# A change to a kernel

A Trainium2 kernel in raw Bass. Each change is traced through the code before it is run; then its result is given, and at the end why.

## The inputs

From the reference program:

~~~python
D_MODEL = 1024
BATCH = 1
SEQ = 256
DEPTH = 1
D_MIX = D_MODEL
HEAD_DIM = 64
D_RWKV = D_MIX // 2
D_NSA = D_MIX - D_RWKV
RWKV_HEADS = D_RWKV // HEAD_DIM
NSA_Q_HEADS = D_NSA // HEAD_DIM
NSA_KV_HEADS = 2
NSA_GROUP = NSA_Q_HEADS // NSA_KV_HEADS
D_KV = NSA_KV_HEADS * HEAD_DIM
LORA_W = 64
LORA_A = 64
LORA_G = 128
RWKV_SIZES = (D_RWKV, D_RWKV, D_RWKV, LORA_W, LORA_A, LORA_G)
N_RWKV_COLS = sum(RWKV_SIZES)
CMP_BLOCK = 32
CMP_STRIDE = 16
CMP_HIDDEN = 256
SEL_BLOCK = 64
SEL_TOPK = 16
WINDOW = 512
Q_BLOCK = 128
NSA_SIZES = (D_NSA, D_KV, D_KV, D_KV, D_KV, D_KV, D_KV, 3 * NSA_Q_HEADS)
N_NSA_COLS = sum(NSA_SIZES)
N_IN = N_RWKV_COLS + N_NSA_COLS
D_FF = -(-8 * D_MODEL // (3 * 256)) * 256
NORM_EPS = 1e-6
GN_EPS = 64e-5
NEG = -1e30
BIG = 1e30
DEPTH_2 = 2
EPS = 1e-6
BLOCK_Q = 128
D_FF_2 = 2816
GLA_HEADS = 4
GLA_DK = 64
GLA_DV = 128
GLA_GATE_RANK = 16
GLA_GATE_NORMALIZER = 16.0
GLA_CHUNK = 64
FOX_HEADS = 8
FOX_DH = 64
DSA_HEADS = 16
DSA_DH = 64
def setup_inputs(seed=0):
    out = dict(first_inputs(seed))
    for name, value in second_inputs(seed + 1).items():
        if name != "x":
            out[name + "_2"] = value
    return out
def setup_inputs(seed=0):
    import zlib
    import numpy as np
    out = dict(_drawn_inputs(seed))
    spreads = {}
    factors = {'rwkv_k_k': 2.725,
     'rwkv_lnx_w': 2.933,
     'rwkv_lnx_b': 4.095,
     'nsa_pe_k': 5.528,
     'gla_b_gate_2': 5.475,
     'gla_norm_g_2': 3.893,
     'mla_kv_norm_g_2': 8.0,
     'final_norm_g_2': 2.73}
    for name, (base, spread) in spreads.items():
        noise = np.random.default_rng([zlib.crc32(name.encode()), seed]).standard_normal(out[name].shape)
        drawn = base * np.exp(spread * noise) if base else spread * noise
        out[name] = __import__('jax').numpy.asarray(drawn.astype(out[name].dtype))
    for name, factor in factors.items():
        out[name] = (out[name] * factor).astype(out[name].dtype)
    return out
~~~

## The kernel

This version passes the check below. Parts that the changes do not touch are left out, as marked.

~~~python
from contextlib import ExitStack
import numpy as np
import concourse.bass as bass
from concourse import mybir
F32 = mybir.dt.float32
F32R = mybir.dt.float32r
U8 = mybir.dt.uint8
ALU = mybir.AluOpType
ACT = mybir.ActivationFunctionType
AX = mybir.AxisListType
P = 128
T, D = 256, 1024
TT, KC = T // P, D // P
F = 2816
FC = F // P
HD = 64
# ... lines 17 to 45 left out
            + [("tok", 0), ("tok", 1), ("gate", 0)])
EVEN_ITEMS = ([("small", 0)] + [("col", b) for b in range(4)] + [("gz", 0), ("gz", 1)]
              + [("tok", t, n) for n in range(3) for t in range(TT)] + [("col", b) for b in range(12, 24)])
GLA_AFTER = {("col", 12): 0, ("col", 13): 1, ("col", 14): 2}
FOX_FROM = 15
ODD_ITEMS = ([("ki", 0), ("small", 0)] + [("ckv", t) for t in range(TT)] + [("qi", j) for j in range(4)]
             + [("q", 0), ("q", 1)] + [("kh", j) for j in range(4)] + [("q", 2), ("q", 3)]
             + [("vh", t, n) for t in range(TT) for n in range(2)]
             + [it for j in range(4, 8) for it in (("q", j), ("kh", j))])
DSA_STEPS = {4: (0, 1, 2, 3), 5: (4, 5, 6, 7), 6: (8, 9, 10, 11), 7: (12, 13)}
DSA_LATER = 14
FIRST = COL["reverse"][0]
RWKV_UNITS = 16
QUADS = RWKV_UNITS // 4
LAST_LEVEL = (LEVELS - 2) * QUADS
HALF_FROM = 3 * QUADS
def build(nc, x_in, wstream, gains, consts_in, masks_in, scratch, out):
    ctx = ExitStack()
    with ctx:
        at = {}
        def sb(name, shape, dt=F32):
            at[name] = nc.sbuf_base
            return ctx.enter_context(nc.sbuf_tensor(name, shape, dt))
        def over(name, shape, under, skip=0):
# ... lines 70 to 76 stand in the diff
                 "A_read P_ps P_ev dM_ps M_ready MT_ps Mt_ready rhs_ps rhs_ev sa_ps sa_ev y_ps s_ps y_ev s_ev var_ready "
                 "grs_ready yn_ready ynT_ps ynT_ev cmp_z cmp_h cmp_row cmp_hT cmp_hact cmp_kv cmp_ready "
                 "gates_ready gates_ps gate_tok S_ps max_ready p_ready pT_ps npT_ev pT_ev0 pT_ev1 o_ps o_ready oT_ps gk_ab gk_cs "
                 "gla_k go_ready f_ps gla_ready c_ss c_rs c_n c_ps c_ev w_ps w_ev dbias_ready idx_ps idx_relu idx_acc sel_ready t5_ps t5_sb t5_out "
                 "t5_in stored").split()
        s = {n: ctx.enter_context(nc.semaphore(n)) for n in names}
        x = sb("x", [P, TT, D])
        xn = sb("xn", [P, TT, D])
        uT = sb("uT", [P, KC, T])
        yT = sb("yT", [P, KC, T])
        inh = sb("inh", [P, KC * 3 * P])
        gb = inh[:, 0:2 * D].rearrange("p (a b) -> p a b", b=D)
        sb("gate_r", [P, 2 * KC * 24])
        ring = sb("ring", [P, RING, SLOT])
        ffb = sb("ffb", [P, 4, T])
        cst = sb("cst", [P, NCONST])
        msk = sb("msk", [P, MASKS], U8)
        small = sb("small", [P, 256])
        WK = 20480
        wk = sb("wk", [P, WK])
        ps = [ctx.enter_context(nc.psum_tensor(f"ps{i}", [P, 512], F32)) for i in range(8)]
        def C(name, lo=0, hi=None):
            o, n = COL[name]
            return cst[:, o + lo:o + (n if hi is None else hi)]
        def W(off, *shape):
            n = int(np.prod(shape))
            a = wk[:, off:off + n]
            if len(shape) == 2:
                a = a.rearrange("p (a b) -> p a b", b=shape[1])
            if len(shape) == 3:
                a = a.rearrange("p (a b c) -> p a b c", b=shape[1], c=shape[2])
            return a
        ident = C("ident")
        w_gu = over("w_gu", [P, 2, 2, 2 * D], "wk")
        w_dn = over("w_dn", [P, 2, 2, D], "wk", 8 * D)
        h_r = over("h_r", [P, 2, 2, T], "ffb")
        ring_r = over("ring_r", [P, RING, SLOT], "ring")
        w_h = {"even": [over(f"even_h{i}", [P, KC, 3 * P], "wk", o) for i, o in enumerate((17408, 9728))],
               "in": [over("in_h", [P, KC, 3 * P], "inh")] * 2,
               "odd": [over(f"odd_h{i}", [P, KC, 3 * P], "wk", o) for i, o in enumerate((4096, 9216))]}
        w_gate = [over(f"gate_w{i}", [P, KC * 24], "gate_r", KC * 24 * i) for i in range(2)]
        w_osmall = [over(f"odd_small{i}", [P, KC * 8], "gate_r", KC * 8 * i) for i in range(2)]
        w_small = [over(f"even_small{i}", [P, KC * 40], "wk", 14336 + KC * 40 * i) for i in range(2)]
        wo_h = [over(f"out_h{i}", [P, SLOT], "wk", o) for i, o in enumerate((13312, 17408, 10240))]
# ... lines 121 to 130 stand in the diff
            return small[:, 24 + c:25 + c] if n == 3 else C("gain_c", KC * n + c, KC * n + c + 1)
        den, nmax, rden = small[:, 160:176], small[:, 12:16], small[:, 16:24]
        pr, pk, pv = W(0, 4, T), W(1024, 4, T), W(2048, 4, T)
        gg, kk, kp = W(3072, 4, T), W(4096, 4, T), W(1024, 4, T)
        sgm, agm = xn[:, 0, :].rearrange("p (a b) -> p a b", b=T), xn[:, 1, :].rearrange("p (a b) -> p a b", b=T)
        ytok = W(5120, TT, 512)
        tmp = W(5120, 4, T)
        arT = W(6144, 4, TT, 2 * P)
        bT, kT_ = W(8192, 4, TT * P), W(9216, 4, TT * P)
        AA4 = [W(10240, 4, 512), W(12288, 4, 512), xn[:].rearrange("p t (u n) -> p (t u) n", n=512),
               uT[:].rearrange("p (u c) n -> p u (c n)", u=4)]
        E1, E2, E3, cs = W(10240, 4, T), W(11264, 4, T), W(12288, 4, T), W(13312, 4, T)
        Mm, Mt = W(14336, RWKV_UNITS, P), W(0, RWKV_UNITS, P)
        raw = W(14336, 4, 257)
        Pb = W(16384, 2, 512)
        csp = W(16384, 4, T)
        lora = W(17408, 2, T)
        td = W(17920, T)
        tg = W(18176, T)
        hrow = W(17408, 2, T)
        qT = W(18432, 4, T)
        ksT, kwT = W(19456, 2, T), W(19968, 2, T)
        vtok = [W(17920, 512), W(5632, 512)]
        A_PAIRS = {("tok", 0): 0, ("tok", 1): 1, ("gate", 0): 2}
# ... lines 155 to 168 left out
        obr = gb[:, 1, 0:512].rearrange("p (h n) -> p h n", h=8)
        onsa = gb[:, 0, :].rearrange("p (t n) -> p t n", t=TT)
# ... lines 171 to 180 left out
        def att_units(kind):
            units = []
            for t in range(TT):
                K, tk = P * (t + 1), slice(t * P, (t + 1) * P)
                if kind == "nsa":
                    for b in range(3):
                        for h in range(8):
                            g, slope = h // 4, 2.0 ** -(h + 1)
                            u = dict(q=qT[:, h % 4, tk], scale=slope)
# ... lines 190 to 197 left out
                if kind == "fox":
                    for h in range(8):
                        units.insert(2 * h + t, dict(
                            q=fqT[:, h // 2, tk], k=fkT[h // 4][:, h // 2 % 2, h % 2, 0:K], K=K, scale=1.0,
                            v=[evtok[:, kt, 512 + h * HD:512 + (h + 1) * HD] for kt in range(t + 1)],
                            dist=fbias[t][:, h, :]))
                if kind == "dsa":
                    for h in range(16):
                        units.append(dict(q=oqT[:, h // 2, tk], k=khT[h % 2][:, h // 2, 0:K], K=K, scale=1.0,
# ... lines 207 to 217 left out
        fbias = [W(3072, 8, P), xn[:].rearrange("p t (c n) -> p (t c) n", n=T)]
# ... lines 219 to 227 left out
        fPp = inh[:, 2 * D:2 * D + 3 * T].rearrange("p (a n) -> p a n", a=3)
        fPT = [inh[:, 3 * T:4 * T], inh[:, 2 * D + 3 * T:2 * D + 4 * T]]
        oqT = W(0, 8, T)
        khT = [W(2048, 8, T), xn[:].rearrange("p t (c n) -> p (t c) n", n=T)]
# ... lines 232 to 248 left out
        for n, it in enumerate(EVEN_ITEMS):
# ... lines 250 to 253 left out
        for n, it in enumerate(ODD_ITEMS):
# ... lines 255 to 266 left out
        for k, items in (("in", IN_ITEMS), ("even", EVEN_ITEMS), ("odd", ODD_ITEMS)):
            for n in range(len(items)):
                late = n - {"in": len(items), "even": EVEN_ITEMS.index(("col", 12)), "odd": ODD_ITEMS.index(("q", 4))}[k]
                bank = 4 + (late % 3 if late >= 0 else (IB[k] + n) % 4)
                BANK_BEFORE.append(max([q + 1 for q, o in enumerate(ITEM_BANK) if o == bank], default=0))
# ... lines 272 to 281 left out
        TN = {n: i for i, n in enumerate([0, 1, 3, 4, 5, 6, 7, 8])}
# ... lines 283 to 287 left out
        SUM = {1: 0, 2: 1, 3: 1, 4: 2, 5: 3, 6: 4, 7: 5, 8: 6, 9: 7}
        SQ_PARTS = {n: 3 if n in (0, 4, 7, 9) else 2 for n in range(10)}
        SQ0 = {n: sum(SQ_PARTS[m] for m in range(n)) for n in range(10)}
        PARTS = [(t, half) for t in range(TT) for half in range(2)]
# ... lines 292 to 298 left out
        def _(sp):
# ... lines 300 to 316 left out
            for t in range(TT):
                for half in range(2):
                    sp.wait_ge(s[("out0_ready", "out1_ready")[t]], half + 1)
# ... lines 320 to 325 left out
        def _(pe):
# ... lines 327 to 330 left out
            def x_T(n, t, c0, c1):
                for c in range(c0, c1):
                    last = pe.transpose(xT_at(n, t, c), x[:, t, c * P:(c + 1) * P], ident)
                last.then_inc(s["xT_ps"], 1)
            def first_T(n, half):
                if n in (4, 7, 9):
                    return
                pe.wait_ge(s["x_done"], 4 * SUM[n] + half + 1)
                x_T(n, 0, 4 * half, 4 * half + 4)
            def norm_T(n):
                if n in (0, 4, 7):
                    for t in range(TT):
                        pe.wait_ge(s["diag_ready"], 2 * TN[n] + t + 1)
                        for c in range(KC):
                            last = mm(xT_at(n, t, c), x[:, t, c * P:(c + 1) * P], diag[:, t, :])
                            if c % 4 == 3 or t and c % 2:
                                last.then_inc(s["xT_ps"], 1)
                else:
                    for half in range(2):
                        pe.wait_ge(s["x_done"], 4 * SUM[n] + 2 + half + 1)
# ... lines 351 to 362 left out
            def gate_up(j, between=None):
                for m in range(2):
                    if m and between:
                        between()
                    for k in range(KC):
                        for n, (a, b) in enumerate(PASSES):
# ... lines 369 to 371 left out
                    last.then_inc(s[("gu_gate", "gu_ps")[m]], 1)
            def first_gate_up(norm):
# ... lines 374 to 379 left out
                for m in range(2):
# ... lines 381 to 385 left out
                    last.then_inc(s[("gu_gate", "gu_ps")[m]], 1)
            def spread_rstd(norm):
# ... lines 388 to 390 left out
                last.then_inc(s["bc_ps"], 1)
                if norm == 1:
                    mm(ps[1][0:16, 0:384], C("t5")[0:32, :], C("t5_onehot")[0:32, :]).then_inc(s["t5_ps"], 1)
            def down_part(j, t, half, start, stop):
                for n, (a, b) in enumerate(PASSES):
# ... lines 396 to 398 left out
            def down(j, start):
                for t, half in PARTS:
                    last = down_part(j, t, half, start, False)
                last.then_inc(s["down_done"], 1)
            def ffn(f, norm):
                q = FC * f
                def step(c, r=0):
                    pe.wait_ge(s["lo_a"], r + (q + c + 1))
                    if q + c >= 2:
                        pe.wait_ge(s["h_ready"], r + (q + c - 1))
# ... lines 409 to 412 left out
                    if 0 < c < FC - 1:
                        pe.wait_ge(s["lo_b"], r + (q + c))
                        pe.wait_ge(s["h_ready"], r + (q + c))
# ... lines 416 to 426 left out
                pe.wait_ge(s["lo_b"], q + FC - 1)
                pe.wait_ge(s["h_ready"], q + FC - 1)
                for t, half in PARTS[0:3]:
                    down_part(FC - 2, t, half, False, False)
                pe.wait_ge(s["lo_b"], q + FC)
                pe.wait_ge(s["h_ready"], q + FC)
                for t, half in PARTS[0:3]:
                    down_part(FC - 1, t, half, False, True).then_inc(s["acc_done"], 1)
                first_T(n, 0)
                down_part(FC - 2, 1, 1, False, False).then_inc(s["down_done"], 1)
                first_T(n, 1)
                down_part(FC - 1, 1, 1, False, True).then_inc(s["down_done"], 1)
# ... lines 439 to 461 left out
            def out_proj(o, b):
# ... lines 463 to 465 left out
                def part(c, t, half):
                    f = c % 3 * D + half * 512
                    for m, (a, p) in enumerate(PASSES):
# ... lines 469 to 485 left out
                for c in range(2 if o == 0 else 0, KC):
# ... lines 487 to 493 left out
                    for t, half in PARTS[0:3]:
                        last = part(c, t, half)
                        if c == KC - 1:
                            last.then_inc(s["acc_done"], 1)
# ... lines 498 to 515 left out
            def parts(kind, blk):
                pe.wait_ge(s["lo_blk"], PB[kind] + blk + 1)
                i = (BASE[kind_slot(kind)] + blk // 3) % RING
                return w_h[kind][blk // 3 % 2], ring_r[:, i, :].rearrange("p (k f) -> p k f", k=KC)
            def col_split(kind, bank, blk, norm=None, between={}):
# ... lines 521 to 526 left out
                for k in range(KC):
                    if k in between:
                        between[k]()
                    for n, (a, b) in enumerate(PASSES):
# ... lines 531 to 533 left out
            def tok_split(kind, bank, blk, t, lo, hi):
                w = parts(kind, blk)
                for k in range(KC):
                    for n, (a, b) in enumerate(PASSES):
                        last = mm(bank[:, 0:hi - lo], uT_r[b][:, k, t * P:(t + 1) * P], w[a][:, k, lo:hi],
# ... lines 539 to 543 left out
            def w_in():
                b = BASE["w_in"]
                for n, it in enumerate(IN_ITEMS):
# ... lines 547 to 558 left out
                    else:
                        pe.wait_ge(s["gate_lo"], 1)
                        for k in range(KC):
                            for m, (a, p) in enumerate(PASSES):
# ... lines 563 to 587 left out
            def rwkv_A(p):
                t, c, k = p // 4, p % 4, p // 2
                tk = slice(t * P, (t + 1) * P)
# ... lines 591 to 596 left out
                rows_ = [slice(HD * h, HD * (h + 1)) for h in range(2)]
                for h, r in enumerate(rows_):
                    mm(ps[h][:, 0:256], bT[r, c, tk], arT[r, c, t, :])
                for h, r in enumerate(rows_):
# ... lines 601 to 603 left out
                for h, r in enumerate(rows_):
                    mm(ps[2 + h][:, p % 2 * P:(p % 2 + 1) * P], arT[r, c, t, 0:P], bT[r, c, tk]
                       ).then_inc(s["Mm_ps"], 1)
            def rwkv():
# ... lines 608 to 650 left out
                for t in range(TT):
# ... lines 652 to 682 left out
                    for c in range(4):
# ... lines 684 to 686 left out
                        for h in (2 * c, 2 * c + 1):
                            A, oh, hs = AA4[2 * t + h // 4], o[:, h % 2 * HD:(h % 2 + 1) * HD], slice(h * HD, (h + 1) * HD)
                            mm(oh, A[:, h % 4, 128:256], SA[:, hs], not t, False)
                            last = mm(oh, A[:, h % 4, 384:512], vtok[t][:, hs], False, True)
# ... lines 691 to 833 left out
            def even_in():
                b = BASE["even_in"]
                for n, it in enumerate(EVEN_ITEMS):
# ... lines 837 to 869 left out
            def gla_A(t):
                tk = slice(t * P, (t + 1) * P)
# ... lines 872 to 875 left out
            def gla_y(t):
                tk = slice(t * P, (t + 1) * P)
# ... lines 878 to 905 left out
            def odd_in():
# ... lines 907 to 916 left out
                for n, it in enumerate(ODD_ITEMS):
# ... lines 918 to 924 left out
                    elif it[0] == "q":
# ... lines 926 to 928 left out
                        else:
                            steps = {2 + 2 * i: (lambda st=st: dsa(st)) for i, st in enumerate(DSA_STEPS[it[1]][:-1])}
# ... lines 931 to 933 left out
                    elif it[0] == "small":
                        pe.wait_ge(s["small_lo"], 2)
                        for k in range(KC):
                            for m, (a, p) in enumerate(PASSES):
# ... lines 938 to 987 left out
            ffn(1, 3)
            norm_T(4)
            even_in()
            gla_T(0)
            gla_T(1)
            fox(len(UN["fox"]) + 2)
            out_proj(1, BASE["even_out"])
            ffn(2, 5)
            norm_T(6)
            ffn(3, 6)
            norm_T(7)
            odd_in()
            out_proj(2, BASE["odd_out"])
            ffn(4, 8)
        @block.scalar
        def _(act):
            cnt = {}
            def A(ins, name="a_step", n=1):
                cnt[name] = cnt.get(name, 0) + n
                ins.then_inc(s[name], n)
                act.wait_ge(s[name], cnt[name])
            def squares(n):
                parts = [(0, 0, D), (1, 0, 512), (1, 512, D)] if SQ_PARTS[n] == 3 else [(0, 0, D), (1, 0, D)]
                for i, (t, lo, hi) in enumerate(parts):
# ... lines 1012 to 1021 stand in the diff
                    if c % 4 == 0 or t and c % 2 == 0:
                        act.wait_ge(s["xT_ps"], 6 * TN[n] + (2 + c // 2 if t else c // 4) + 1)
                    act.mul(uT_r[0][:, c, t * P:(t + 1) * P], xT_at(n, t, c), gain_c(n, c)).then_inc(s["uT_hi"], 1)
            def norm(n):
                if n in (0, 4, 7):
                    squares(n)
                    split_hi(n, 0)
                    if n == 0:
                        hi_block("in", 0)
                    split_hi(n, 1)
                    for blk in range(1, LOOK[PROJ_OF[n]]):
                        hi_block(PROJ_OF[n], blk)
                else:
                    if n == 3:
                        act.wait_ge(s["g23_ready"], 1)
                    for t in range(TT):
                        split_hi(n, t)
                    if n == 1:
                        for i in range(2):
                            act.dma_start(gb[:, i, :], gains[:, i * D:(i + 1) * D]).then_inc(s[f"gain{i}"], 16)
                    if n == 3:
                        squares(2)
                    else:
                        squares(n)
            def hi_block(kind, blk):
# ... lines 1047 to 1049 left out
                act.copy(w_h[kind][blk // 3 % 2][:, :, f:f + P],
                         slot(i).rearrange("p (k f) -> p k f", k=KC)[:, :, f:f + P]).then_inc(s["hi_blk"], 1)
# ... lines 1052 to 1055 left out
            def hi_a(f, c, r=0, rr=0):
                q, i = FC * f, BASE[f"ffn{f}"] + c
                act.wait_ge(s[f"land{i % RING}"], rr + 16 * (i // RING + 1))
                if q + c >= 2:
                    act.wait_ge(s["gu_ps"], r + (q + c - 1))
                act.copy(w_gu[:, c % 2, 0, :], slot(i)[:, 0:2 * D]).then_inc(s["hi_a"], 1)
            def hi_b(f, c, r=0):
                q, i = FC * f, BASE[f"ffn{f}"] + c
                if q + c >= 2:
                    act.wait_ge(s["down_done"], r + (q + c - 1))
                act.copy(w_dn[:, c % 2, 0, :], slot(i)[:, 2 * D:3 * D]).then_inc(s["hi_b"], 1)
            def ffn(f, norm):
                q = FC * f
                def step(c, r=0, rr=0):
                    act.wait_ge(s["gs_ready"], r + (q + c + 1))
                    act.activation(sg[:, c % 2, :], sg[:, c % 2, :], ACT.Silu).then_inc(s["silu_ready"], 1)
                    if c + 2 < FC:
                        hi_a(f, c + 2, r, rr)
                    elif f in NEXT_FFN:
                        hi_a(NEXT_FFN[f], c + 2 - FC)
# ... lines 1076 to 1078 left out
                    elif f == 3 and c == FC - 1:
                        act.wait_ge(s["gu_ps"], q + FC)
                        hi_block("odd", 0)
                        act.copy(w_osmall[0][:, :], C("odd_small")).then_inc(s["small_hi"], 1)
                    if c + 1 < FC:
                        hi_b(f, c + 1, r)
                hi_b(f, 0)
                if norm == 3:
                    squares(3)
                act.wait_ge(s["bc_ps"], f + 1)
                act.copy(bc[:], ps[0][:, 0:T]).then_inc(s["bc_ready"], 1)
# ... lines 1090 to 1100 left out
            def w_in():
                for n, it in enumerate(IN_ITEMS):
# ... lines 1103 to 1133 left out
                    elif name == "col" and j in (20, 21):
                        for g in range(2):
                            r = slice(g * HD, (g + 1) * HD)
# ... lines 1137 to 1156 left out
            def decays(c):
                for t in range(TT):
                    tk = slice(t * P, (t + 1) * P)
                    i = 2 * c + t
                    for o, src, sc, b0 in ((E1, cs, -DECAY, 32), (E2, cs, DECAY, 40), (E3, csp, -DECAY, 32)):
                        act.activation(o[:, c, tk], src[:, c, tk], ACT.Exp, scale=sc,
                                       bias=small[:, b0 + i:b0 + i + 1]).then_inc(s["e_ready"], 1)
                if c == 3:
                    act.activation(small[:, 48:52], small[:, 52:56], ACT.Exp, scale=-DECAY).then_inc(s["e_ready"], 1)
# ... lines 1166 to 1205 left out
            def nsa(i):
                units = UN["nsa"]
                n = len(units)
                if 1 <= i < n + 1:
# ... lines 1210 to 1215 left out
                    act.activation(nPp[:, u % 3, 0:a["K"]], nSS[:, u % 3, 0:a["K"]], ACT.Exp, scale=-1.0,
                                   bias=nmax[:, u % 4:u % 4 + 1],
                                   accum_out=den[:, u % 16:u % 16 + 1]).then_inc(s["p_ready"], 1)
# ... lines 1219 to 1257 left out
            def w_hi(o, b, c):
# ... lines 1259 to 1262 left out
                f = c % 3 * D
                act.copy(wo_h[o][:, f:f + D], slot(i)[:, f:f + D]).then_inc(s["wo_hi"], 1)
            def out_proj(o, b):
# ... lines 1266 to 1273 left out
                for c in range(3, KC):
# ... lines 1275 to 1277 left out
                    if c >= 6:
                        hi_a(FFN_AFTER_OUT[o], c - 6)
            def fox(i):
                units, b = UN["fox"], UB["fox"]
                n = len(units)
                if 1 <= i < n + 1:
# ... lines 1284 to 1287 left out
                    act.activation(fPp[:, u % 3, 0:a["K"]], fSS[:, u % 3, 0:a["K"]], ACT.Exp, scale=-1.0,
                                   bias=nmax[:, u % 4:u % 4 + 1],
                                   accum_out=den[:, u % 16:u % 16 + 1]).then_inc(s["p_ready"], 1)
# ... lines 1291 to 1296 left out
            def dsa(i):
                units, b = UN["dsa"], UB["dsa"]
                n = len(units)
                if 1 <= i < n + 1:
# ... lines 1301 to 1306 left out
                    act.activation(fPp[:, u % 3, 0:a["K"]], fSS[:, u % 3, 0:a["K"]], ACT.Exp, scale=-1.0,
                                   bias=nmax[:, u % 4:u % 4 + 1],
                                   accum_out=den[:, u % 16:u % 16 + 1]).then_inc(s["p_ready"], 1)
# ... lines 1310 to 1315 left out
            def even_in():
                for n, it in enumerate(EVEN_ITEMS):
# ... lines 1318 to 1332 left out
                    elif it[0] == "col":
# ... lines 1334 to 1342 left out
                        else:
                            if j == 13:
                                act.wait_ge(s["pads_ready"], 5)
                            for g in range(2):
                                r = slice(g * HD, (g + 1) * HD)
                                A(act.copy(fkT[(j - 12) // 4][r, (j - 12) // 2 % 2, g, :], bank[r, :]),
                                  "item_ev" if g else "a_step")
                    else:
                        _, t, w = it
                        lo, nn = (0, 256) if w == 0 else (256 + 384 * (w - 1), 384)
                        A(act.copy(evtok[:, t, lo:lo + nn], bk[:, 0:nn]), "item_ev")
# ... lines 1354 to 1365 left out
            def log_gates():
                A(act.activation(gab, gz, ACT.Abs))
                A(act.activation(fab[0:8, :], fz[0:8, :], ACT.Abs))
                A(act.activation(gab, gab, ACT.Exp, scale=-1.0))
                A(act.activation(fab[0:8, :], fab[0:8, :], ACT.Exp, scale=-1.0))
                A(act.activation(gab, gab, ACT.Ln, bias=1.0))
                A(act.activation(fab[0:8, :], fab[0:8, :], ACT.Ln, bias=1.0), "gk_ab")
            def gla_decays():
                act.wait_ge(s["gk_cs"], 1)
                for c in range(2):
                    for t in range(TT):
                        tk = slice(t * P, (t + 1) * P)
                        i = 2 * c + t
                        act.activation(gE1[:, c, tk], gcs[:, c, tk], ACT.Exp, scale=1 / 16.0,
                                       bias=small[:, 64 + i:65 + i]).then_inc(s["e_ready"], 1)
                        act.activation(gE2[:, c, tk], gcs[:, c, tk], ACT.Exp, scale=-1 / 16.0,
                                       bias=small[:, 72 + i:73 + i]).then_inc(s["e_ready"], 1)
                act.activation(small[:, 80:82], small[:, 84:86], ACT.Exp, scale=1 / 16.0).then_inc(s["e_ready"], 1)
# ... lines 1384 to 1390 left out
            def odd_in():
                for n, it in enumerate(ODD_ITEMS):
# ... lines 1393 to 1411 left out
                    elif it[0] == "ki":
                        act.wait_ge(s["pads_ready"], 6)
                        for g in range(2):
                            r = slice(g * HD, (g + 1) * HD)
                            A(act.copy(kiT[r, g, :], bank[r, :]), "item_ev" if g else "a_step")
                    elif it[0] == "ckv":
                        A(act.copy(ckv[:, j, :], bank), "item_ev")
                        A(act.activation(csc, ckv[:, j, :], ACT.Square, accum_out=small[:, 88 + j:89 + j]), "c_ss")
# ... lines 1420 to 1422 left out
                    elif it[0] == "kh":
                        if j == 0:
                            act.wait_ge(s["pads_ready"], 8)
                        for g in range(2):
                            r = slice(g * HD, (g + 1) * HD)
# ... lines 1428 to 1476 left out
            for half in range(2):
                hs = slice(half * 512, (half + 1) * 512)
                act.wait_ge(s["rstd_ready"], 2 * 9 + 2)
                act.wait_ge(s["xg_ready"], half + 1)
                act.mul(x[:, 1, hs], xn[:, 1, hs], rstd(9)[:, 1:2]).then_inc(s["out1_ready"], 1)
        @block.gpsimd
        def _(gp):
            cnt = {}
            def G(ins, name="g_step"):
                cnt[name] = cnt.get(name, 0) + 1
                ins.then_inc(s[name], 1)
                gp.wait_ge(s[name], cnt[name])
            def rsqrt(o, i, scale, eps, name):
                n = i.shape[1]
                G(gp.tensor_scalar(o, i, scale, eps, ALU.mult, ALU.add))
                G(gp.tensor_tensor(o, o, C("neg_half", 0, n), ALU.pow), name)
            def norm(n):
                o = rstd(n)
                gp.wait_ge(s["ss_ready"], SQ0[n] + 1)
                rsqrt(o[:, 0:1], ss[0], 1.0, 1e-6, "rstd_ready")
                gp.wait_ge(s["ss_ready"], SQ0[n] + 2)
                if SQ_PARTS[n] == 2:
                    rsqrt(o[:, 1:2], ss[1], 1.0, 1e-6, "rstd_ready")
                else:
                    G(gp.tensor_scalar(small[:, 9:10], ss[1], 1.0, 1e-6, ALU.mult, ALU.add))
                    gp.wait_ge(s["ss_ready"], SQ0[n] + 3)
                    G(gp.tensor_tensor(o[:, 1:2], ss[2], small[:, 9:10], ALU.add))
                    G(gp.tensor_tensor(o[:, 1:2], o[:, 1:2], C("neg_half", 0, 1), ALU.pow), "rstd_ready")
            G(gp.memset(raw[:, :, 0:1], 0.0), "scan_in")
            G(gp.memset(zk[:, 2, :], 0.0), "scan_in")
            G(gp.memset(zv[:, 2, :], 0.0), "scan_in")
            gp.wait_ge(s["first_loaded"], 16)
            norm(0)
            gp.wait_ge(s["masks_loaded"], 16)
            G(gp.tensor_copy(msk[:], W(10240, MASKS)), "masks_ready")
            for k in (ksT, kwT, kcT[:]):
                G(gp.memset(k, 0.0), "pads_ready")
            G(gp.memset(Sst, 0.0))
            gp.wait_ge(s["shift_ready"], 14)
            eye = ident.unsqueeze(1).to_broadcast([P, 4, P])
            for k in range(QUADS):
                G(gp.tensor_copy(Mm[:, 4 * k:4 * k + 4, :], eye), "eye_ready")
            gp.wait_ge(s["ab_ready"], 1)
            for k in range(QUADS):
                G(gp.tensor_copy(Mt[:, 4 * k:4 * k + 4, :], eye), "eye_ready")
                if k == 3:
                    gp.wait_ge(s["item_ps"], IB["in"] + len(IN_ITEMS))
                G(gp.memset(AA4[k], 0.0), "id_ready")
            for t in range(TT):
# ... lines 1526 to 1533 stand in the diff
            G(gp.memset(gA, 0.0), "id_ready")
            G(gp.memset(gS, 0.0), "id_ready")
            for t in range(TT):
                gp.wait_ge(s["var_ready"], 2 + t + 1)
                rsqrt(small[:, 128 + 4 * t:132 + 4 * t], small[:, 136 + 4 * t:140 + 4 * t], 1.0 / P, 1e-6, "grs_ready")
            norm(5)
            norm(6)
            norm(7)
            G(gp.memset(kiT, 0.0), "pads_ready")
            G(gp.memset(khT[0], 0.0), "pads_ready")
            gp.wait_ge(s["xT_ps"], 6 * TN[7] + 6)
            G(gp.memset(khT[1], 0.0), "pads_ready")
            gp.wait_ge(s["c_ss"], 2)
            rsqrt(small[:, 90:92], small[:, 88:90], 1.0 / 256, 1e-6, "c_rs")
            gp.wait_ge(s["t5_in"], 16)
            for i, a in enumerate(UN["dsa"]):
                u, K = UB["dsa"] + i, a["K"]
                gp.wait_ge(s["sel_ready"], i // 16 + 1)
                if i >= 4:
                    gp.wait_ge(s["max_ready"], u - 3)
                G(gp.tensor_tensor(dbias[:, i % 4, 0:K], a["t5"], a["sel"], ALU.add), "dbias_ready")
            norm(8)
            norm(9)
        @block.vector
        def _(v):
            cnt = {}
            def V(ins, name="v_step"):
                cnt[name] = cnt.get(name, 0) + 1
                ins.then_inc(s[name], 1)
                v.wait_ge(s[name], cnt[name])
            def spread(n, r):
                for t in range(TT):
                    v.wait_ge(s["rstd_ready"], 2 * n + t + 1)
                    V(v.tensor_scalar(diag[:, t, :], ident, r[:, t:t + 1], None, ALU.mult), "diag_ready")
            def split_lo(n):
                for t in range(TT):
                    for c in range(KC):
                        step = 2 if t else 4
                        v.wait_ge(s["uT_hi"], 16 * TN[n] + KC * t + c // step * step + step)
                        tk = slice(t * P, (t + 1) * P)
# ... lines 1574 to 1590 stand in the diff
                    if n == 0:
                        lo_block("in", 0)
                    split_lo(n)
                else:
                    split_lo(n)
# ... lines 1596 to 1602 stand in the diff
            def lo_block(kind, blk):
                i = (BASE[kind_slot(kind)] + blk // 3) % RING
                v.wait_ge(s["hi_blk"], PB[kind] + blk + 1)
                f = blk % 3 * P
                view = lambda r: r[:, i, :].rearrange("p (k f) -> p k f", k=KC)[:, :, f:f + P]
                v.tensor_tensor(view(ring_r), view(ring), w_h[kind][blk // 3 % 2][:, :, f:f + P].bitcast(F32),
                                ALU.subtract).then_inc(s["lo_blk"], 1)
            def lo_a(f, c, r=0):
                q, i = FC * f, BASE[f"ffn{f}"] + c
                v.wait_ge(s["hi_a"], r + (q + c + 1))
                v.tensor_tensor(w_gu[:, c % 2, 1, :], slot(i)[:, 0:2 * D], w_gu[:, c % 2, 0, :].bitcast(F32),
                                ALU.subtract).then_inc(s["lo_a"], 1)
            def lo_b(f, c, r=0):
                q, i = FC * f, BASE[f"ffn{f}"] + c
                v.wait_ge(s["hi_b"], r + (q + c + 1))
                v.tensor_tensor(w_dn[:, c % 2, 1, :], slot(i)[:, 2 * D:3 * D], w_dn[:, c % 2, 0, :].bitcast(F32),
                                ALU.subtract).then_inc(s["lo_b"], 1)
                v.wait_ge(s["lo_b"], r + (q + c + 1))
                v.sem_inc(s[f"free{i % RING}"], 1)
            def residual(scale, n, last, value):
                for i, (t, half) in enumerate(PARTS):
                    if i < 3:
                        v.wait_ge(s["acc_done"], 3 * SUM[n] + i + 1)
                    else:
                        v.wait_ge(s[last], value)
                    xs = x[:, t, half * 512:(half + 1) * 512]
                    V(v.scalar_tensor_tensor(xs, ps[2 * t + half][:, :], scale, xs, ALU.mult, ALU.add), "x_done")
            def ffn(f, scale):
                q = FC * f
                def step(c, r=0):
                    n = q + c
                    h, hr = sg[:, c % 2, :], h_r[:, c % 2, :, :]
                    v.wait_ge(s["gu_gate"], r + (n + 1))
                    v.tensor_tensor(h, ps[4 + c % 2][:, 0:T], bc[:], ALU.mult).then_inc(s["gs_ready"], 1)
                    v.wait_ge(s["gu_ps"], r + (n + 1))
                    v.tensor_tensor(us[:], ps[6 + c % 2][:, 0:T], bc[:], ALU.mult).then_inc(s["us_ready"], 1)
                    v.wait_ge(s["us_ready"], r + (n + 1))
                    v.wait_ge(s["silu_ready"], r + (n + 1))
                    v.tensor_tensor(h, h, us[:], ALU.mult).then_inc(s["h_mul"], 1)
                    v.wait_ge(s["h_mul"], r + (n + 1))
                    if n >= 2:
                        v.wait_ge(s["down_done"], r + (n - 1))
                    v.tensor_copy(hr[:, 0, :], h).then_inc(s["h_hi"], 1)
                    v.wait_ge(s["h_hi"], r + (n + 1))
                    v.tensor_tensor(hr[:, 1, :], h, hr[:, 0, :].bitcast(F32), ALU.subtract).then_inc(s["h_ready"], 1)
                    if c + 2 < FC:
                        lo_a(f, c + 2, r)
                    elif f in NEXT_FFN and c == FC - 2:
                        lo_a(NEXT_FFN[f], 0)
                    elif f == 1 and c == FC - 2:
                        lo_block("even", 0)
                        v.wait_ge(s["small_hi"], 1)
                        v.tensor_tensor(w_small[1][:, :], C("even_small"), w_small[0][:, :].bitcast(F32),
                                        ALU.subtract).then_inc(s["small_lo"], 1)
                    elif f == 3 and c == FC - 1:
                        lo_block("odd", 0)
                        v.wait_ge(s["small_hi"], 2)
                        v.tensor_tensor(w_osmall[1][:, :], C("odd_small"), w_osmall[0][:, :].bitcast(F32),
                                        ALU.subtract).then_inc(s["small_lo"], 1)
                    if c + 1 < FC:
                        lo_b(f, c + 1, r)
                lo_b(f, 0)
# ... lines 1665 to 1670 stand in the diff
                for c in range(2 + 4 * LOOPS, FC):
                    step(c)
                residual(scale, NORM_AFTER_FFN[f], "down_done", q + FC)
            def w_in():
                v.wait_ge(s["scan_in"], 3)
                order = {j: n for n, it in enumerate(IN_ITEMS) if it[0] == "col" for j in [it[1]]}
                dst = [lora[:, 0, :], lora[:, 1, :]] + [m[:, j, :] for m in (pk, pr, pv) for j in range(4)]
                def shift(js):
                    for j in js:
                        v.wait_ge(s["item_ev"], IB["in"] + order[j] + 1)
                        V(v.tensor_tensor(dst[j], raw[:, j % 4, 0:256], raw[:, j % 4, 1:257], ALU.subtract))
                        V(v.scalar_tensor_tensor(dst[j], dst[j], C("mu", j, j + 1), raw[:, j % 4, 1:257],
                                                 ALU.mult, ALU.add), "shift_ready")
                        v.sem_inc(s["raw_free"], 1)
                        if j == 10:
                            v.wait_ge(s["gate_hi"], 1)
                            v.tensor_tensor(w_gate[1][:, :], C("gate_w"), w_gate[0][:, :].bitcast(F32),
                                            ALU.subtract).then_inc(s["gate_lo"], 1)
                lo_block("in", 1)
                lo_block("in", 2)
                for j in range(6):
                    shift([j])
                    lo_block("in", j + 3)
                for c in range(4):
# ... lines 1695 to 1724 left out
                for c in range(4):
                    for t in range(TT):
                        tk = slice(t * P, (t + 1) * P)
# ... lines 1728 to 1758 left out
            def rwkv():
# ... lines 1760 to 1775 left out
                for q in range((LEVELS - 1) * QUADS):
# ... lines 1777 to 1781 left out
                    lv, qs = q // QUADS + 1, slice(4 * (q % QUADS), 4 * (q % QUADS) + 4)
# ... lines 1783 to 1806 left out
                for hh in range(2):
                    r = slice(hh * HD, (hh + 1) * HD)
# ... lines 1809 to 1843 left out
            def nsa(i):
# ... lines 1845 to 1849 left out
                V(v.tensor_tensor_reduce(nSS[:, i % 3, 0:K], ps[3 + i % 2][:, 0:K], a["dist"], -a["scale"], 3e38,
# ... lines 1851 to 1868 left out
            def rwkv_out(t):
                v.wait_ge(s["ynT_ps"], t + 1)
                tk = slice(t * P, (t + 1) * P)
# ... lines 1872 to 1920 left out
            def piece(o, j):
                v.wait_ge(s["y_hi"], Y0[o] + j + 1)
                if PIECES[o][j] is None:
                    ins = v.tensor_tensor(uT_r[1][:, 0:4, :], yT[:, 0:4, :], uT_r[0][:, 0:4, :].bitcast(F32),
                                          ALU.subtract)
                else:
                    t, half, _, bank = PIECES[o][j]
                    n = 2 if t == "heads" else 4
                    at_ = ((slice(None), slice(half, half + 2), slice(0, T)) if t == "heads" else
                           (slice(None), slice(4 * half, 4 * half + 4), slice(t * P, (t + 1) * P)))
                    ins = v.tensor_tensor(uT_r[1][at_], ps[bank][:, :].rearrange("p (c n) -> p c n", c=n),
                                          uT_r[0][at_].bitcast(F32), ALU.subtract)
                ins.then_inc(s["y_lo"], 1)
            def w_lo(o, b, c):
                v.wait_ge(s["wo_hi"], KC * o + c + 1)
                i, f = (b + c // 3) % RING, c % 3 * D
                v.tensor_tensor(ring_r[:, i, f:f + D], ring[:, i, f:f + D], wo_h[o][:, f:f + D].bitcast(F32),
                                ALU.subtract).then_inc(s["wo_lo"], 1)
            def out_proj(o, b):
# ... lines 1940 to 1950 left out
                for c in range(3 if o else 4, KC):
                    w_lo(o, b, c)
                    if c >= 6:
                        lo_a(FFN_AFTER_OUT[o], c - 6)
                residual(1.0, NORM_AFTER_OUT[o], "op_chunk", KC * o + KC)
            def even_in():
# ... lines 1957 to 1970 left out
                for c in range(2):
                    for t in range(TT):
                        tk = slice(t * P, (t + 1) * P)
# ... lines 1974 to 1997 left out
                for hh in range(2):
                    r = slice(hh * HD, (hh + 1) * HD)
# ... lines 2000 to 2039 left out
            def gla_out(t):
                v.wait_ge(s["ynT_ps"], 3 + t)
                v.wait_ge(s["go_ready"], 1)
                tk = slice(t * P, (t + 1) * P)
# ... lines 2044 to 2106 left out
            V(v.tensor_tensor(small[:, 24:24 + KC], C("gain_c", 2 * KC, 3 * KC), C("gain_c", 3 * KC, 4 * KC), ALU.mult),
              "g23_ready")
# ... lines 2109 to 2124 left out
            v.wait_ge(s["ss_ready"], SQ0[9] + 1)
            for half in range(2):
                hs = slice(half * 512, (half + 1) * 512)
                V(v.tensor_tensor(xn[:, 1, hs], x[:, 1, hs], gb[:, 1, hs], ALU.mult), "xg_ready")
            v.wait_ge(s["rstd_ready"], 2 * 9 + 1)
            for half in range(2):
                hs = slice(half * 512, (half + 1) * 512)
                V(v.scalar_tensor_tensor(x[:, 0, hs], x[:, 0, hs], rstd(9)[:, 0:1], gb[:, 1, hs], ALU.mult, ALU.mult),
                  "out0_ready")
# ... lines 2134 to 2138 left out
def row_blocks(w):
    w = np.concatenate([w, np.zeros((P, D), w.dtype)]).reshape(3, 3, P, D)
    return [np.ascontiguousarray(w[i].transpose(1, 0, 2)).reshape(P, SLOT) for i in range(3)]
def ffn_slots(gate, up, down):
    g, u = (m.reshape(KC, P, FC, P).transpose(2, 1, 0, 3).reshape(FC, P, D) for m in (gate, up))
    return list(np.concatenate([g, u, down.reshape(FC, P, D)], axis=2))
# ... lines 2145 to 2150 left out
def lay_out(i):
# ... lines 2152 to 2176 left out
    uk = i["mla_w_uk_2"][0].transpose(2, 0, 1).reshape(2, P, D).transpose(1, 0, 2).reshape(P, 2 * D)
    uv = i["mla_w_uv_2"][0].transpose(1, 0, 2).reshape(2, P, D).transpose(1, 0, 2).reshape(P, 2 * D)
# ... lines 2179 to 2202 left out
    c = {
# ... lines 2204 to 2206 left out
        "even_small": small_w(np.concatenate([ev, np.zeros((D, 1), ev.dtype)], axis=1),
# ... lines 2208 to 2229 left out
def kernel(**inputs):
# ... lines 2231 to 2236 left out
    out = nc.dram_tensor("out_dram", (T, D), F32, kind="ExternalOutput").ap()
    build(nc, **args, scratch=scratch, out=out)
    r = run_bass_kernel_spmd(nc, [arrays], core_ids=[0])
    return r.results[0]["out_dram"].reshape(1, T, D)
~~~

## The check

Each version is built for the chip and then run in the instruction-level simulator with its race detector on. The run must end, and the outputs must be finite and agree with the reference within bounds. A version can fail by a data race, a semaphore race, a deadlock, NaN or inf, wrong values, a read of memory that it has not written, or a refusal by the build. The simulator fills memory that was never written with NaN and refuses most reads of bytes that still belong to an earlier tile.

## Change 1, to the kernel above

~~~diff
--- before.py
+++ after.py
@@ -70,7 +70,7 @@
             return nc.alloc_sbuf_tensor_at(name, shape, F32R, offset=at[under] + 4 * skip)
         names = ("x0_loaded x1_loaded first_loaded consts_loaded masks_loaded masks_ready gain0 gain1 land0 land1 "
                  "land2 land3 free0 free1 free2 free3 a_step v_step g_step ss_ready rstd_ready diag_ready x_done "
-                 "g23_ready xg_ready x2_done out0_ready out1_ready xT_ps acc_done bc_ps bc_ready gu_gate gu_ps gs_ready us_ready silu_ready h_mul h_hi h_ready down_done hi_a hi_b lo_a lo_b hi_blk lo_blk "
+                 "g23_ready xg_ready xg2_ready out0_ready out1_ready xT_ps acc_done bc_ps bc_ready gu_gate gu_ps gs_ready us_ready silu_ready h_mul h_hi h_ready down_done hi_a hi_b lo_a lo_b hi_blk lo_blk "
                  "small_hi small_lo gate_hi gate_lo uT_hi uT_lo rwkv_ready y_hi y_lo wo_hi wo_lo op_chunk "
                  "item_ps item_ev shift_ready lora_in raw_free kk_sq n2_ps kk_clamped kk_sqrt rk_ready bon_ps "
                  "bonus_read pads_ready eye_ready csm_ready e_ready scan_in ab_ready tok_ps tok_ev id_ready A_ps Mm_ps "
@@ -121,10 +121,12 @@
         uT_r = [over("uT_h", [P, KC, T], "uT"), over("uT_l", [P, KC, T], "yT")]
         sg = wk[:, 12 * D:12 * D + 2 * T].rearrange("p (a b) -> p a b", a=2)
         ss = [small[:, 0:1], small[:, 1:2], small[:, 8:9]]
+        ss3 = [small[:, 242:243], small[:, 243:244]]
         diag = xn[:, 1, 0:2 * P].rearrange("p (t n) -> p t n", t=2)
         bc = sb("bc", [P, T])
         us = sb("us", [P, T])
         t5_row = xn[0:16, 1, 512:896]
+        xg2 = wk[:, 16 * D:18 * D].rearrange("p (t n) -> p t n", t=TT)
         def rstd(n):
             return small[:, 4:6] if n == 3 else small[:, 2:4]
         def gain_c(n, c):
@@ -1012,10 +1014,11 @@
                     if n == 0:
                         act.wait_ge(s[f"x{t}_loaded"], 16)
                     elif n == 3:
-                        act.wait_ge(s["x2_done"], 2 * t + 2)
+                        act.wait_ge(s["xg2_ready"], 2 * t + 2)
                     else:
                         act.wait_ge(s["x_done"], 4 * SUM[n] + (2 if not t else 3 if hi == 512 else 4))
-                    A(act.activation(xn[:, 0, lo:hi], x[:, t, lo:hi], ACT.Square, scale=D ** -0.5, accum_out=ss[i]),
+                    A(act.activation(xn[:, 0, lo:hi], (xg2 if n == 3 else x)[:, t, lo:hi], ACT.Square, scale=D ** -0.5,
+                                     accum_out=ss3[i] if n == 3 else ss[i]),
                       "ss_ready")
             def split_hi(n, t):
                 for c in range(KC):
@@ -1526,8 +1529,18 @@
                 gp.wait_ge(s["var_ready"], t + 1)
                 rsqrt(small[:, 96 + 8 * t:104 + 8 * t], small[:, 112 + 8 * t:120 + 8 * t], 1.0 / HD, 64e-5, "grs_ready")
             norm(1)
+            gp.wait_ge(s["gain0"], 16)
+            for i, (t, half) in enumerate(PARTS):
+                hs = slice(half * 512, (half + 1) * 512)
+                gp.wait_ge(s["x_done"], 4 * SUM[2] + i + 1)
+                G(gp.tensor_tensor(xg2[:, t, hs], x[:, t, hs], gb[:, 0, hs], ALU.mult), "xg2_ready")
             norm(2)
-            norm(3)
+            G(gp.tensor_tensor(small[:, 10:12], rstd(2), rstd(2), ALU.mult))
+            for t in range(TT):
+                o = rstd(3)[:, t:t + 1]
+                gp.wait_ge(s["ss_ready"], SQ0[3] + t + 1)
+                G(gp.tensor_tensor(o, ss3[t], small[:, 10 + t:11 + t], ALU.mult))
+                rsqrt(o, o, 1.0, 1e-6, "rstd_ready")
             norm(4)
             for k in fkT:
                 G(gp.memset(k, 0.0), "pads_ready")
@@ -1574,17 +1587,12 @@
                         v.scalar_tensor_tensor(uT_r[1][:, c, tk], xT_at(n, t, c), gain_c(n, c),
                                                uT_r[0][:, c, tk].bitcast(F32), ALU.mult, ALU.subtract
                                                ).then_inc(s["uT_lo"], 1)
-            def first_block(n):
-                v.wait_ge(s["gain0"], 16)
+            def first_block():
                 for t in range(TT):
-                    v.wait_ge(s["rstd_ready"], 2 * 2 + t + 1)
                     for half in range(2):
                         hs = slice(half * 512, (half + 1) * 512)
                         V(v.scalar_tensor_tensor(x[:, t, hs], x[:, t, hs], rstd(2)[:, t:t + 1], gb[:, 0, hs],
-                                                 ALU.mult, ALU.mult), "x2_done")
-                for t in range(TT):
-                    v.wait_ge(s["rstd_ready"], 2 * 3 + t + 1)
-                V(v.tensor_tensor(small[:, 6:8], rstd(2), rstd(3), ALU.mult))
+                                                 ALU.mult, ALU.mult))
             def norm(n):
                 if n in (0, 4, 7):
                     spread(n, rstd(n))
@@ -1596,7 +1604,8 @@
                     if n in (3, 6):
                         lo_a(NEXT_FFN[n // 2 - 1], 1)
                     if n == 3:
-                        first_block(n)
+                        v.wait_ge(s["rstd_ready"], 2 * 3 + 2)
+                        V(v.tensor_tensor(small[:, 6:8], rstd(2), rstd(3), ALU.mult))
                         spread(n, small[:, 6:8])
                     else:
                         spread(n, rstd(n))
@@ -1665,6 +1674,9 @@
                 v.wait_ge(s["bc_ready"], f + 1)
                 step(0)
                 step(1)
+                if f == 1:
+                    v.wait_ge(s["xg2_ready"], 2 * TT)
+                    first_block()
                 with v.Fori(0, 4 * LOOPS, 4) as r:
                     for j in range(4):
                         step(2 + j, r)
~~~

### Trace

**Step 1. The hunks.**
- Names: `x2_done` goes and `xg2_ready` comes; the semaphore count is unchanged.
- Views: `ss3` = `small` columns 242 and 243; `xg2` = `wk[:, 16384:18432]` as [P, 2, 1024].
- Scalar `squares`: for n == 3 it waits on `xg2_ready`, reads `xg2` and accumulates into `ss3`.
- GpSimd: after `norm(1)` it waits `gain0`, writes `xg2` in four pieces, runs `norm(2)`, writes `small[:, 10:12]`, then builds `rstd(3)` = `small[:, 4:6]`.
- Vector `first_block`: loses its waits and the product into `small[:, 6:8]`, and uses `v_step`.
- Vector `norm`: for n == 3 it waits `rstd_ready` 8, then forms the product.
- Vector `ffn`: for f == 1, after `step(1)`, it waits `xg2_ready` 4 and calls `first_block()`.

**Step 2. Is the arithmetic the same?** The old code squared y = x·rstd2·g. The new one sums (x·g)² with `scale=D ** -0.5`, giving m = mean((xg)²). rstd2 is constant along a row, so mean(y²) = m·rstd2². GpSimd forms `small[:, 10:12]` = rstd2², multiplies `ss3[t]` by column 10+t, and `rsqrt(o, o, 1.0, 1e-6, ...)` adds eps and raises to `neg_half`. That equals the old rstd3 up to rounding. `small[:, 6:8]` is still rstd2·rstd3, so `spread` sees the same operand.

**Step 3. Counts on `xg2_ready` and `x_done`.** SUM[2] = 1, so the four pieces wait `x_done` 5, 6, 7, 8. Residual 0 (after `out_proj`) supplies 1..4 and the residual of `ffn(0)` supplies 5..8, in PARTS order (0,0), (0,1), (1,0), (1,1). After the pieces `xg2_ready` is 1, 2, 3, 4. Scalar waits 2·0+2 = 2 for t = 0, when both halves of row block 0 exist, and 4 for t = 1. Vector waits 2·TT = 4. Only GpSimd increments it, each increment awaited by `G`. These agree.

**Step 4. Counts on `ss_ready` and `rstd_ready`.** SQ_PARTS gives 3, 2, 2, 2, so SQ0[2] = 5 and SQ0[3] = 7. Scalar runs `squares(2)` in `norm(3)` and `squares(3)` in `ffn(1)`: values 6, 7, then 8, 9. GpSimd waits 6 and 7 in `norm(2)`, then 8 and 9. `rstd_ready` reaches 6 after `norm(2)`, then 7 and 8, since only the second operation of `rsqrt` uses that name. Vector waits 8 and `spread(3, ...)` waits 7 and 8. `norm(4)` continues from 8, so no later number shifts.

**Step 5. Could this close a cycle?** GpSimd needs `gain0` (issued by Scalar in its `norm(1)`) and `x_done` 8 (Vector, end of `ffn(0)`). Scalar's `squares(2)` needs only `x_done` 6 and 8. Its `hi_b(1, 0)` needs `down_done` 21, which the first feed-forward supplies. Then `squares(3)` needs `xg2_ready` 4, which GpSimd produces before it waits for any square of norm 2. Vector waits `rstd_ready` 8 after `split_lo(3)`, whose `uT_hi` comes from Scalar before `squares(2)`. No edge returns: the old wait of Scalar on Vector's `x2_done` is gone. `first_block` after `step(1)` merely delays later `h_ready` values; GpSimd, which feeds its wait, had passed that point already.

**Step 6. Does `first_block` overwrite x while something reads it?** Four readers use the old x.
- TensorE transposes for norm 3: each bank of results increments `xT_ps`, Scalar's `split_hi(3)` waits on it, and Vector's `split_lo(3)` waits on `uT_hi`, all before `ffn(1)`.
- Scalar's `squares(2)`: `ss_ready` 6 and 7 → GpSimd `norm(2)` → `rstd_ready` 8, awaited by Vector.
- GpSimd's products: `v.wait_ge(s["xg2_ready"], 2 * TT)`.
- `squares(3)` no longer reads x.

The next readers follow the residual of `ffn(1)`, by `x_done` or norm 4's `diag_ready`, and that residual runs on Vector after four `V` calls that each wait for completion. So y2 is in x before the addition.

**Step 7. Are the operands of `first_block` still valid there?** It reads `rstd(2)` = `small[:, 2:4]`, which `norm(4)` also writes. GpSimd's `norm(4)` waits `ss_ready` 10, whose square waits for `x_done` of the `ffn(1)` residual, later than `first_block`. It reads `gb[:, 0, :]` with its own `gain0` wait removed; `xg2_ready` comes from GpSimd after `gp.wait_ge(s["gain0"], 16)`, the full DMA count, so the order carries over. `fPT[0]` at `inh[:, 768:1024]` overlaps that gain, but fox units run after `ffn(1)`.

**Step 8. Who else uses `wk[16384:18432]`?** `w_gu` ends at 8192, `w_dn` at 12288, `sg` at 12800, and `wo_h[0]` covers 13312 to 16384, touching without overlap. `Pb`, `lora`, `hrow` and `vtok[0]` lie in the range but belong to the first mixer, finished through `out_proj(0)` before `x_done` 5. `even_h0` covers 17408 to 20480 and does overlap: can `hi_block("even", 0)` land too early? Scalar's call is in left-out lines, but Vector's partner `lo_block("even", 0)` stands at f == 1, c == FC − 2, and the call inside Scalar's `step` would follow `squares(3)`, which precedes the steps and whose `A` waits for completion. GpSimd's writes precede those squares by `xg2_ready`. The destination of the `t5_in` load is left out; it cannot be placed here.

**Step 9. Small columns and scratch.** `ss3` separate from `ss` matters: `squares(3)` may now run before GpSimd has read the norm 2 sums, and nothing orders them. With columns 242 and 243 it does not touch columns 0 and 1, so that hazard closes. Columns 10 and 11 are below `nmax` at 12 and above `small[:, 9:10]`. No printed line uses 10, 11, 242 or 243 otherwise; left-out uses are unknown. Scratch `xn[:, 0, :]` is separate from `diag` and `t5_row` in `xn[:, 1, ...]`, and successive squares are serialised by `A`.

**Step 10. Legality.** The Trainium skill's GPSIMD page bars that engine from PSUM; every new GpSimd operand is in SBUF, fp32, per partition. That page warns about reading partitions another core wrote; here each partition reads itself and `G` waits besides. The DMA page's full-16 rule is met for `gain0`.

**Step 11. Weighing.** The riskiest new access is the delayed in-place write of x in `first_block`; `v.wait_ge(s["xg2_ready"], 2 * TT)` closes it for GpSimd, and the `rstd_ready` 8 wait for Scalar. The overlap of `xg2` with `even_h0` is ordered by Scalar's own completed squares. What remains is unseen use of the small columns or of the `xg2` range. The forecast is a pass.

Verdict before the run: it passes the check (chance of passing: 88 in 100).

### Result

The version passed the check. It also gave the right result on a Trainium2 chip.

## Why change 1 passed

A near version failed with a data race:

~~~text
RaceCondition: Single-core race (core 0)
WRITE(small) without proper synchronization with prior op READ(small) which is Pool instruction #43, but this WRITE is only synchronized with Pool instructions through #40.
Prior Instruction I-9502 :  PL TensorScalarPtr wait:S[ss_ready]>=6 out=[dt.float32@small_set+2:[[256, 128], [1, 1]]] in=[dt.float32@small_set:[[256, 128], [1, 1]], 1, 0.000001] op0=AluOpType.mult reverse0=False op1=AluOpType.add reverse1=False apply_transpose=False is_tensor_scalar_addr=False is_scalar_tensor_tensor=False is_tensor_tensor_scan=False negate_second_output=False  update:S[g_step]++1
[cut]
~~~

From that version to this one:

~~~diff
--- before.py
+++ after.py
@@ -122,4 +122,5 @@
         sg = wk[:, 12 * D:12 * D + 2 * T].rearrange("p (a b) -> p a b", a=2)
         ss = [small[:, 0:1], small[:, 1:2], small[:, 8:9]]
+        ss3 = [small[:, 242:243], small[:, 243:244]]
         diag = xn[:, 1, 0:2 * P].rearrange("p (t n) -> p t n", t=2)
         bc = sb("bc", [P, T])
@@ -1018,5 +1019,5 @@
                         act.wait_ge(s["x_done"], 4 * SUM[n] + (2 if not t else 3 if hi == 512 else 4))
                     A(act.activation(xn[:, 0, lo:hi], (xg2 if n == 3 else x)[:, t, lo:hi], ACT.Square, scale=D ** -0.5,
-                                     accum_out=ss[i]),
+                                     accum_out=ss3[i] if n == 3 else ss[i]),
                       "ss_ready")
             def split_hi(n, t):
@@ -1539,5 +1540,5 @@
                 o = rstd(3)[:, t:t + 1]
                 gp.wait_ge(s["ss_ready"], SQ0[3] + t + 1)
-                G(gp.tensor_tensor(o, ss[t], small[:, 10 + t:11 + t], ALU.mult))
+                G(gp.tensor_tensor(o, ss3[t], small[:, 10 + t:11 + t], ALU.mult))
                 rsqrt(o, o, 1.0, 1e-6, "rstd_ready")
             norm(4)
~~~

The change lets Scalar square norm 3 early: its wait is now `act.wait_ge(s["xg2_ready"], 2 * t + 2)`, which GpSimd meets before `norm(2)`. In the old code `x2_done` came from Vector after `rstd_ready`, so GpSimd had already read the norm 2 sums. That protection is gone.

The line that replaces it is `ss3 = [small[:, 242:243], small[:, 243:244]]`, with `accum_out=ss3[i] if n == 3 else ss[i]`. The norm 3 sums land in columns that GpSimd's `norm(2)` does not read.

The near version had `accum_out=ss[i]`. Its message names the earlier read: a Pool operation waiting `ss_ready` >= 6, reading column 0 of `small` and writing column 2. That is the first operation of `rsqrt(o[:, 0:1], ss[0], ...)` in `norm(2)`, since SQ0[2] + 1 = 6. The writer is cut off; likely it is the `accum_out` of the first square of norm 3. It knew Pool only through #40, while the read is #43.

The rule comes from the code and the message: a buffer that another engine reads may be rewritten only after a wait that covers its last reader. `xg2_ready` covers the products, not the later read of the sums.

The trace in hindsight. The forecast was right. Step 9 decided it: `squares(3)` may run before GpSimd has read the norm 2 sums, "nothing orders them", and columns 242 and 243 remove the clash. The near version's race shows exactly that hazard. Recounted: SQ0[2] = 5, SQ0[3] = 7, `x_done` 5 to 8, `rstd_ready` 8, `xg2` at 16384 to 18432; all hold. One count in step 6 is false: it says that four readers use the old x, but its list has three, since `squares(3)` now reads `xg2`; the ordering it gives for those three holds. Step 8 rested on left-out lines for Scalar's `hi_block("even", 0)` and for the `t5_in` load, and step 9 for other uses of columns 10, 11, 242 and 243; the pass shows no race there in the simulator, and the chip run gave the right result.

To carry over. When a wait is moved to an earlier event so that a producer may run ahead, check every buffer that producer writes, accumulator columns included, for a reader that only the old wait covered.
